# A change to a kernel

A Trainium2 kernel in raw Bass. Each change is traced through the code before it is run; then its result is given, and at the end why.

## The inputs

From the reference program:

~~~python
D_MODEL = 1024
BATCH = 1
SEQ = 2048
DEPTH = 1
DEC_BATCH = 8
DEC_SEQ = 1
PAST_LEN = 16384
PAGE_SIZE = 128
N_HEADS = 8
N_KV_HEADS = 2
HEAD_DIM = 64
Q_GROUP = N_HEADS // N_KV_HEADS
ATTN_DIM = N_HEADS * HEAD_DIM
KV_DIM = N_KV_HEADS * HEAD_DIM
WINDOW = 128
ATTN_BLOCK = WINDOW
ROPE_THETA = 10000.0
ATTN_SCALE = HEAD_DIM ** -0.5
CONV_CH = D_MODEL - ATTN_DIM
CONV_WIDTH = 31
MIX_DIM = ATTN_DIM + CONV_CH
IN_DIM = ATTN_DIM + 2 * KV_DIM + 2 * CONV_CH
N_GROUPS = 4
EXPERTS_PER_GROUP = 8
N_EXPERTS = N_GROUPS * EXPERTS_PER_GROUP
TOP_K_IN_GROUP = 2
D_FF_EXPERT = 256
DISPATCH_BLOCK = 128
LN_EPS = 1e-5
NEG_INF = -1e30
ALPHA = (2.0 * DEPTH) ** 0.25
BETA = (8.0 * DEPTH) ** -0.25
kernel_name = "hymba_swa_sink_conformer_hiermoe_step"
_drawn_inputs = setup_inputs
def setup_inputs(seed: int = 0) -> dict:
    key = jax.random.key(seed)
    ks = jax.random.split(key, 24)
    def nrm(k, shape, scale):
        return jax.random.normal(k, shape, jnp.float32) * scale
    col_scale = jnp.ones((IN_DIM,), jnp.float32).at[ATTN_DIM + KV_DIM:ATTN_DIM + 2 * KV_DIM].set(BETA)
    return {
        "x_prompt": nrm(ks[0], (BATCH, SEQ, D_MODEL), 1.0),
        "x_sample": nrm(ks[1], (DEC_BATCH, DEC_SEQ, D_MODEL), 1.0),
        "cache_k": nrm(ks[2], (DEPTH, DEC_BATCH, WINDOW, N_KV_HEADS, HEAD_DIM), 1.0),
        "cache_v": nrm(ks[3], (DEPTH, DEC_BATCH, WINDOW, N_KV_HEADS, HEAD_DIM), 0.5),
        "state_conv": nrm(ks[4], (DEPTH, DEC_BATCH, CONV_WIDTH - 1, CONV_CH), 0.5),
        "w_in": nrm(ks[5], (DEPTH, D_MODEL, IN_DIM), D_MODEL ** -0.5) * col_scale,
        "b_in": nrm(ks[6], (DEPTH, IN_DIM), 0.02),
        "sinks": nrm(ks[7], (DEPTH, N_HEADS), 1.0),
        "conv_w": nrm(ks[8], (DEPTH, CONV_WIDTH, CONV_CH), CONV_WIDTH ** -0.5),
        "conv_b": nrm(ks[9], (DEPTH, CONV_CH), 0.02),
        "ln_conv_g": 1.0 + nrm(ks[10], (DEPTH, CONV_CH), 0.05),
        "ln_conv_b": nrm(ks[11], (DEPTH, CONV_CH), 0.02),
        "w_out": nrm(ks[12], (DEPTH, MIX_DIM, D_MODEL), MIX_DIM ** -0.5) * BETA,
        "b_out": nrm(ks[13], (DEPTH, D_MODEL), 0.02),
        "ln1_g": 1.0 + nrm(ks[14], (DEPTH, D_MODEL), 0.05),
        "ln1_b": nrm(ks[15], (DEPTH, D_MODEL), 0.02),
        "w_router_group": nrm(ks[16], (DEPTH, D_MODEL, N_GROUPS), D_MODEL ** -0.5),
        "w_router_expert": nrm(ks[17], (DEPTH, D_MODEL, N_GROUPS, EXPERTS_PER_GROUP), D_MODEL ** -0.5),
        "w1": nrm(ks[18], (DEPTH, N_EXPERTS, D_MODEL, D_FF_EXPERT), D_MODEL ** -0.5),
        "w3": nrm(ks[19], (DEPTH, N_EXPERTS, D_MODEL, D_FF_EXPERT), D_MODEL ** -0.5),
        "w2": nrm(ks[20], (DEPTH, N_EXPERTS, D_FF_EXPERT, D_MODEL), D_FF_EXPERT ** -0.5) * BETA,
        "ln2_g": 1.0 + nrm(ks[21], (DEPTH, D_MODEL), 0.05),
        "ln2_b": nrm(ks[22], (DEPTH, D_MODEL), 0.02),
    }
def setup_inputs(seed=0):
    import zlib
    import numpy as np
    out = dict(_drawn_inputs(seed))
    spreads = {}
    factors = {'sinks': 59.807,
     'conv_b': 4.322,
     'ln_conv_g': 3.164,
     'ln_conv_b': 7.161,
     'ln2_b': 2.834,
     'b_out': 3.217}
    for name, (base, spread) in spreads.items():
        noise = np.random.default_rng([zlib.crc32(name.encode()), seed]).standard_normal(out[name].shape)
        drawn = base * np.exp(spread * noise) if base else spread * noise
        out[name] = __import__('jax').numpy.asarray(drawn.astype(out[name].dtype))
    for name, factor in factors.items():
        out[name] = (out[name] * factor).astype(out[name].dtype)
    return out
~~~

## The kernel

This version passes the check below. Parts that the changes do not touch are left out, as marked.

~~~python
from contextlib import ExitStack, nullcontext
import numpy as np
import concourse.bass as bass
from concourse import mybir
F32 = mybir.dt.float32
I32 = mybir.dt.int32
U32 = mybir.dt.uint32
ALU = mybir.AluOpType
ACT = mybir.ActivationFunctionType
AX = mybir.AxisListType.X
P = 128
D = 1024
# ... lines 13 to 17 left out
AD = HEADS * HD
KVD = KVH * HD
# ... lines 20 to 24 left out
NE = NG * EPG
# ... lines 26 to 34 left out
NT = SEQ // P
TOK = SEQ + DEC
PAIRS = 2 * TOK
U = P // 2
NU = (PAIRS + NE * U - 2) // U
# ... lines 40 to 45 left out
CHUNKS = 16
MAXC = -(-TOK // P)
NBT = 2 * NB
assert NBT <= P
EARLY = 4
SEEN = 11
FEWEST = (PAIRS - EARLY * U) // P + 1
UN = 6
CAP = MAXC * P
# ... lines 55 to 91 left out
def empty_slots():
    slot = np.arange(NE * CAP)
    expert = slot // CAP
    spare = TOK + slot % U + (expert + (expert == NE - 1) * (slot // U % 2)) % 4 * U
    return np.stack([spare, np.zeros(NE * CAP)], 1).astype(np.float32)
# ... lines 97 to 132 left out
def after(eng, sem, tile, per=1):
    if isinstance(tile, int) and tile < 0:
        return
    eng.wait_ge(sem, (tile + 1) * per)
SEMS = """const_in params_in wc_in0 wc_in1 wc_in2 wqkv_in w_out_in xt_in0 xt_in1 g_init ln1_in pad_in
pe_x pe_prod pair_sum d_ok a_ok xt_first c_ev sig_ok u_ok u_st ug_in toe_in0 toe_in1
pe_q q_ev kv_ev rope_q rope_k pe_T T_ev pe_scA pe_scB scA_ev scB_ev nmA_ok nmB_ok expA_ok expB_ok pA_ok pB_ok
# ... lines 140 to 142 left out
oh_ok pe_rk rk_ev slot_ok sc_out0 sc_out1 last_out s_cache s_row s_vs
# ... lines 144 to 146 left out
early_li early_ix early_xg early_pe early_act early_ve early_add
ln2_in c_in0 c_in1 c_in2 c_in3 c_in4 c_in5 c_va c_rs c_yv c_out
""".split()
def layer(nc, a, o, scratch):
    with ExitStack() as ctx:
        s = {n: ctx.enter_context(nc.semaphore(n)) for n in SEMS}
        def sb(name, cols, dt=F32, rows=P):
            return ctx.enter_context(nc.sbuf_tensor(name, [rows, cols], dt))
# ... lines 155 to 157 left out
        h_pieces, acc_dram, slots_dram, u_dram, conv_dram, at_dram = scratch
# ... lines 159 to 177 left out
        ln_g, ln_b, bx = (lnx[:, D * i:D * (i + 1)] for i in range(3))
        b_conv, b_qkv = ln_g[:, 0:2 * CH], bx[:, 0:QKV]
# ... lines 180 to 200 left out
        k_r = take(KVD)
# ... lines 202 to 206 left out
        V = [take(KVD) for _ in range(3)]
# ... lines 208 to 285 left out
        lists = take(2 * U * UN)
        list_cols = view(take(2 * U), w=2, i=2, t=32)
# ... lines 288 to 300 left out
        tick = sb("tick", 64, rows=1)
# ... lines 302 to 304 left out
        c_sum = take(NT + 1)
        c_two = take(2)
        c_sq = xgT[0].rearrange("p k t -> p (k t)")
        LANDED = ((0, 1), (1, 2), (2, 4), (4, 7), (7, 12), (12, NT + 1))
        RSTD = tuple((t, min(t + 2, NT)) for t in range(0, NT, 2)) + ((NT, NT + 1),)
        LAG = 3
        def part_of(t, parts):
            return [lo <= t < hi for lo, hi in parts].index(True)
        def landed(eng, t):
            q = part_of(t, LANDED)
            lo, hi = LANDED[q]
            eng.wait_ge(s[f"c_in{q}"], 16 * (hi - lo))
        assert FEWEST >= UN and NE * U > EARLY * U
        EARLY_PE = {"turned": (1, 2), "up": (3, 4), "turned_g": (5, 7), "down": (6, 8)}
        EARLY_ACT = {"turned": (1, 2), "sigmoid": (3, 4), "turned_g": (5, 6)}
        EARLY_VE = {"gated": (1, 2), "result": (3, 4)}
        early = smp[:, 0:4]
        early_idx = idx[:, RING + 1:RING + 3]
        done_n, done_u, done_step = smp[:, 8:8 + EARLY], smp[:, 16:17 + EARLY], smp[:, 24:24 + EARLY]
        tok_done = smp[:, 32:33]
        early_xg = [work[:, 8608:8608 + D], mixT[1].rearrange("p k t -> p (k t)")]
        early_T = [(P0[:, :], P1[:, :]), (bank_T[:, 0:512], bank_T[:, 512:])]
        early_flat = [flat_ptB, dn_copy[1][:, 0:D]]
        early_xT = [view(buf, k=KD, t=P) for buf in early_flat]
        early_up = [M1, P0]
        early_buf = [zl[:, :], dn_copy[1][:, D:2 * D]]
        e_sg, e_gs, e_gu, e_gT = ([buf[:, FF * i:FF * (i + 1)] for buf in early_buf] for i in range(4))
        early_gp = [P1[:, 0:FF], P1[:, FF:2 * FF]]
        early_dn = [(bank_S[:, 0:512], bank_S[:, 512:]), (M1[:, :], P1[:, :])]
        early_ye = [ye[:, AW * (i + 1):AW * (i + 2)] for i in range(2)]
        block = ctx.enter_context(nc.Block())
        CONV_IN = list(range(NT + 1))
        QKV_IN = [NT] + list(range(NT))
        OUT_IN = [NT] + list(range(NT))
        LOADS = CONV_IN + QKV_IN
        STEPS = NT + 3
        OUT = [PAIR[0]] + [PAIR[c % 2 == 0] for c in range(1, NT + 1)]
        SAMPLE_AT = {1: 1, 2: 2, 3: 3, 5: 4, 6: 5, 7: 6, 10: 9}
        BY_PE = (0, NT - 1, NT)
        h_parts = flat_ptB
        CHUNK_OF = [(0, 1), (2, 3)] + [(step + 2,) for step in range(2, CHUNKS - 2)]
        CHUNK_OF += [()] * (STEPS - len(CHUNK_OF))
        def rows_of(tile):
            return DEC if tile == NT else P
        def set_bank(half, i):
            at = (i % KVH) * 4 * P + (i // KVH) * 2 * P
            return (bank_S, bank_T)[half][:, at:at + 2 * P]
        def quarter_rows(q):
            return slice(32 * q, 32 * q + DEC)
# ... lines 354 to 360 stand in the diff
                return r[1]
            return (flat_ptA, flat_ptB)[load - 2] if load in (2, 3) else xT[load % 2]
        def xT_of(load):
            buf = xbuf(load)
            return view(buf, k=KD, t=P) if LOADS[load] < NT else view(buf[:, 0:KD * DEC], k=KD, t=DEC)
        def mix_of(c):
            return mixT[c % 2] if OUT_IN[c] < NT else mix_sT
        @block.sync
        def _(sp):
            def load_xT(load):
                tile = LOADS[load]
                if load == FIRST_X:
                    sp.wait_ge(s["pe_prod"], 7 * PAIRS_IN)
                elif load not in (2, 3):
                    after(sp, s["pe_x"], load - 2)
                if 4 <= load < NT + 2:
                    sp.wait_ge(s["pair_sum"], 4 * min(load // 2 - 1, PAIRS_IN))
                if tile == NT:
                    sp.dma_start(xbuf(load)[:, 0:KD * DEC], a["xt_sample"]).then_inc(x_landed(load)[0], 16)
                else:
                    sp.dma_start(xbuf(load), a["xt_prompt"][tile]).then_inc(x_landed(load)[0], 16)
            def load_w_conv(piece, k0, k1):
                src = a["w_conv"].rearrange("p (k n) -> p k n", k=KD)[:, k0:k1, :]
                sp.dma_start(w_conv[:, k0:k1, :], src).then_inc(s[f"wc_in{piece}"], 16)
            def gather_windows(t):
                sp.wait_ge(s["u_st"], 16 * (t + 1))
                for c in range(2):
                    cols = slice(c * 256, (c + 1) * 256)
                    near = u_dram[P * t:P * (t + 1), cols].rearrange("(w j) p -> j w p", j=32)
                    far = u_dram[P * t + 32:P * (t + 1) + 32, cols].rearrange("(w j) p -> j w p", j=32)
                    sp.dma_start(ug[c * SPAN:c * SPAN + 32, 4 * t:4 * t + 4, :], near).then_inc(s["ug_in"], 16)
                    sp.dma_start(ug[c * SPAN + 32:(c + 1) * SPAN, 4 * t:4 * t + 4, :],
                                 far[0:SPAN - 32]).then_inc(s["ug_in"], 16)
            def load_toe(chunk):
                after(sp, s["pe_cv"], chunk - 2)
                sp.dma_start(big[:, 22528 + 1024 * (chunk % 2):22528 + 1024 * (chunk % 2 + 1)],
                             a["toe"][chunk]).then_inc(s[f"toe_in{chunk % 2}"], 16)
            load_xT(0)
            load_w_conv(0, 0, 2)
            load_w_conv(1, 2, 6)
            load_w_conv(2, 6, KD)
            load_xT(1)
            load_xT(2)
            load_xT(3)
            sp.dma_start(u_dram[0:TAPS - 1, :], a["zeros"][0:TAPS - 1, 0:CH]).then_inc(s["pad_in"], 16)
            def bulk(i):
                if i == 3:
                    sp.dma_start(w_qkv, a["w_qkv"].rearrange("p (k n) -> p k n", k=KD)).then_inc(s["wqkv_in"], 16)
                if i == 4:
                    sp.dma_start(slots_dram, a["slots"]).then_inc(s["early_out"], 16)
                    sp.dma_start(u_dram[TAPS - 1 + SEQ:, :], a["zeros"][0:2, 0:CH]).then_inc(s["early_out"], 16)
                if 5 <= i <= 8:
                    rows, at = (h_dram, acc_dram)[i % 2], TOK + (i - 5) // 2 * P
                    sp.dma_start(rows[at:at + P, :], a["zeros"][:, 0:AW if i % 2 else D]).then_inc(s["early_out"], 16)
                if i == 9:
                    for src, dst in (("cache_k", "new_k_sample"), ("cache_v", "new_v_sample")):
                        sp.dma_start(o[dst][:, 0:WIN - 1, :], a[src][:, 1:WIN, :]).then_inc(s["early_out"], 16)
                if i > SEEN:
                    sp.dma_start(h_dram[P * (i - 1):P * i, :], a["zeros"][:, 0:D]).then_inc(s["early_out"], 16)
                if i == 10:
                    sp.dma_start(o["new_conv_sample"][:, 0:TAPS - 2, :], a["state_conv"][:, 1:TAPS - 1, :]).then_inc(s["early_out"], 16)
            for i, tile in enumerate(CONV_IN):
                if 2 <= i < NT and i % 2 == 0:
                    load_xT(i + 2)
                    if i + 3 <= NT + 1:
                        load_xT(i + 3)
                if i == NT - 2:
                    sp.wait_ge(s["pe_prod"], 7 * (PAIRS_IN - 1) + 4)
                    load_toe(0)
                    load_toe(1)
# ... lines 431 to 440 stand in the diff
                else:
                    sp.dma_start(o["new_conv_sample"][:, TAPS - 2, :], u[i % 2][0:DEC, :]).then_inc(s["s_row"], 16)
                bulk(i)
                if tile == NT - 1:
                    sp.dma_start(o["new_conv_prompt"], u[i % 2][P - TAPS + 1:P, :]).then_inc(s["last_out"], 16)
            def load_matrix(i, q, m):
                e, at = i * WR + q, q * WCOLS + 2 * D * m
                k = 2 if m == 2 else KD
                if not isinstance(e, int):
                    sp.wait_ge(s["eids_ok"], 1)
                if not isinstance(e, int) or e:
                    sp.wait_ge(s[f"w{m}_ld"], e * 16)
                src = a[("w1", "w3", "w2")[m]][bass.ds(q * EPG + i, 1)].rearrange("e (p k) n -> (e p) (k n)", k=k)
                sp.dma_start(wmem[:, at:at + 2 * D], src).then_inc(s[f"w{m}_ld"], 16)
            def load_conv(c):
                tile = OUT_IN[c]
                if tile == NT:
                    return
                after(sp, s["z_ev"], c - 2)
                sp.wait_ge(s["cvd_st0"], 64)
                if tile >= 4:
                    sp.wait_ge(s["cvd_st1"], 64)
                sp.dma_start(cn[c % 2], conv_dram[P * tile:P * (tile + 1), :]).then_inc(s[f"cn_in{c % 2}"], 16)
            def load_attn(c):
                tile = OUT_IN[c]
                if tile == NT:
                    return
                if c > 2:
                    after(sp, s["pe_o1"], c - 2)
                sp.wait_ge(s["at_st"], 16 * (tile + 1))
                sp.dma_start(mixT[c % 2][:, 0:G, :].rearrange("p g t -> p (g t)"), at_dram[tile]).then_inc(s[f"am_in{c % 2}"], 16)
            def load_x(c):
                tile = OUT_IN[c]
                after(sp, s["o1_ev"], c - 2)
                if tile == NT:
                    for q in range(4):
                        cols = slice(256 * q, 256 * (q + 1))
                        sp.dma_start(xb[0][quarter_rows(q), cols], a["x_sample"][:, cols]).then_inc(s["xr_in0"], 16)
                else:
                    sp.dma_start(xb[c % 2], a["x_prompt"][P * tile:P * (tile + 1), :]).then_inc(s[f"xr_in{c % 2}"], 16)
            def store_h(c):
                tile = OUT_IN[c]
                n = rows_of(tile)
                after(sp, s["h_ok"], c)
                sp.dma_start(h_dram[P * tile:P * tile + n, :], r[c % 2][0:n, :]).then_inc(s[f"h_out{c % 2}"], 16)
                sp.dma_start(acc_dram[P * tile:P * tile + n, 0:D], r[c % 2][0:n, :]).then_inc(s[f"h_out{c % 2}"], 16)
            def store_sum(c):
                tile = OUT_IN[c]
                n = rows_of(tile)
                after(sp, s["ro_ev"], c)
                sp.dma_start(acc_dram[P * tile:P * tile + n, D:AW], hsum[c % 2][0:n, :]).then_inc(s[f"sum_out{c % 2}"], 16)
            def reload_h(c):
                tile = OUT_IN[c]
                sp.wait_ge(s[f"h_out{c % 2}"], 32 * (c // 2 + 1))
                after(sp, s["hT_ev"], c - 1)
                src = h_dram[P * tile:P * (tile + 1), :].rearrange("(i t) c -> t i c", t=32)
                for j in range(4):
                    sp.dma_start(h_parts[32 * j:32 * (j + 1), :].rearrange("p (i c) -> p i c", i=4),
                                 src[:, :, 256 * j:256 * (j + 1)]).then_inc(s["hp_in"], 16)
            for step in range(STEPS):
                t = step - 2
                if step == NT + 2:
# ... lines 503 to 508 stand in the diff
                if step == 2:
                    sp.wait_ge(s["pe_smp"], 1)
                    sp.dma_start(Vs[0:WIN - 1], a["cache_v"][:, 1:WIN, :].rearrange("b s n -> s b n")).then_inc(s["s_vs"], 16)
                    sp.dma_start(Vs[WIN - 1:WIN], o["new_v_sample"][:, WIN - 1:WIN, :].rearrange("b s n -> s b n")
                                 ).then_inc(s["s_vs"], 16)
                if step == 1:
                    sp.wait_ge(s["kv_ev"], 1)
                    sp.dma_start(o["new_v_sample"][:, WIN - 1, :], v_s[0:DEC, :]).then_inc(s["s_row"], 16)
                    sp.wait_ge(s["rope_k"], 1)
                    sp.dma_start(o["new_k_sample"][:, WIN - 1, :], k_r[0:DEC, :]).then_inc(s["s_row"], 16)
                    sp.wait_ge(s["s_row"], 48)
                if step + 2 < NT + 1:
                    load_xT(NT + 1 + step + 2)
                for chunk in CHUNK_OF[step]:
                    if chunk + 2 < CHUNKS:
                        load_toe(chunk + 2)
                if step == 3:
                    sp.dma_start(ln_g, a["ln1_g"].partition_broadcast(P)).then_inc(s["ln1_in"], 16)
                    sp.wait_ge(s["pe_smp"], 2)
                    sp.dma_start(ln_b, a["ln1_b"].partition_broadcast(P)).then_inc(s["ln1_in"], 16)
                if CHUNKS - 1 in CHUNK_OF[step]:
                    sp.wait_ge(s["cv_ev"], CHUNKS)
                    dst = conv_dram.rearrange("(w i) (c h p) -> c h i w p", i=32, c=2, h=2)
                    for part, (lo, hi) in enumerate(((0, 16), (16, WINS))):
                        for h in range(2):
                            for c in range(2):
                                at = h * 64 + c * 32
                                sp.dma_start(dst[c, h][:, lo:hi, :], conv_sb[at:at + 32, lo:hi, :]).then_inc(s[f"cvd_st{part}"], 16)
                        if part == 0:
                            sp.wait_ge(s["pe_cv"], CHUNKS)
                            sp.dma_start(w_out, a["w_out"].rearrange("p (k n) -> p k n", k=KD)).then_inc(s["w_out_in"], 16)
                if step == NT - 1:
                    load_conv(1)
# ... lines 542 to 563 stand in the diff
                    early_lists()
                if 1 <= c <= NT - 2:
                    load_conv(c + 2)
                if c >= 3:
                    store_sum(c - 3)
                if c >= 1:
                    store_h(c - 1)
                    if c - 1 not in BY_PE:
                        reload_h(c - 1)
                if c + 2 <= NT:
                    if c >= 1:
                        load_attn(c + 2)
                    load_x(c + 2)
                if 1 <= c <= 3 * (WR - 1):
                    if c == 4:
                        sp.wait_ge(s["cvd_st1"], 64)
                    load_matrix(0, 1 + (c - 1) // 3, (c - 1) % 3)
            store_h(NT)
            for c in range(NT - 2, NT + 1):
                store_sum(c)
            sp.dma_start(ln_g, a["ln2_g"].partition_broadcast(P)).then_inc(s["ln2_in"], 16)
            sp.dma_start(ln_b, a["ln2_b"].partition_broadcast(P)).then_inc(s["ln2_in"], 16)
            def list_half(b, h):
                at = sp.value_load(block_i[0:1, bass.ds(2 * b + h + 2 * NBT, 1)], min_val=0, max_val=NE * CAP - U)
                src = slots_dram[bass.ds(at, U), :].rearrange("(a r) w -> a (r w)", a=1)
                sp.dma_start(lists[h::32, 2 * U * b:2 * U * (b + 1)], src.broadcast_to([4, 2 * U])).then_inc(s[f"tab_in{b}"], 16)
            sp.wait_ge(s["sc_out0"], 32 * (NT // 2 + 1))
            sp.wait_ge(s["sc_out1"], 32 * (NT // 2))
            sp.wait_ge(s["eids_ok"], 1)
            list_half(0, 0)
            for b in range(1, UN):
                list_half(b, 0)
                if b > 1:
                    list_half(b, 1)
            n_blocks = sp.value_load(nblk_i[0:1, :], min_val=FEWEST, max_val=NB)
            def replace(i, q):
                done = sp.value_load(cum_i[0:1, bass.ds((i - 1) * WR + q, 1)], min_val=1, max_val=NB + 1)
                sp.wait_ge(s["eids_ok"], 1)
                sp.wait_ge(s["pe_up"], done)
                for m in range(2):
                    load_matrix(i, q, m)
                sp.wait_ge(s["pe_dn"], done)
                load_matrix(i, q, 2)
            with sp.Fori(1, NE // WR) as i:
                for q in range(WR):
                    replace(i, q)
            sp.wait_ge(s["y_out0"], 16 * ((n_blocks + 1) // 2))
            sp.wait_ge(s["y_out1"], 16 * (n_blocks // 2))
            for t in range(NT + 1):
# ... lines 613 to 619 left out
            for sem, v in (("last_out", 3), ("early_out", 9 + NT - SEEN), ("s_row", 3), ("c_out", NT + 1), ("h_out0", NT + 2),
# ... lines 621 to 623 left out
        def _(pe):
            mm, tr = nc.tensor.matmul, nc.tensor.transpose
            def conv_in(i):
# ... lines 627 to 634 left out
                last.then_inc(s["pe_x"], 1)
            def sample_in():
# ... lines 637 to 641 left out
                for k in range(KD):
# ... lines 643 to 645 left out
                    for q in range(4):
                        bank, (tokens, weights) = ((CA[0], value), (CG[0], gate))[q // 2]
                        cols = slice(256 * (q % 2), 256 * (q % 2 + 1))
                        last = mm(bank[quarter_rows(q), cols], tokens, weights[:, cols], start=(k == 0), stop=(k == KD - 1))
                last.then_inc(s["pe_x"], 1)
            def product(dst, lhs, rhs, first, final, freed=0):
                for k in range(KD // 2):
                    last = mm(dst, lhs[:, k, :], rhs[:, k, :], start=(first and k == 0), stop=(final and k == KD // 2 - 1),
                              skip_group_check=not first)
                    if k == 0 and freed:
                        last.then_inc(s["pe_x"], freed)
# ... lines 657 to 685 left out
            def project_in(dst, load, c0, c1, sem):
                lhs, n = xT_of(load), rows_of(LOADS[load])
# ... lines 688 to 690 left out
            def project_sample(load):
                lhs = xT_of(load)
# ... lines 693 to 696 left out
                last.then_inc(s["pe_x"], 1)
            def turn_qk(t):
                after(pe, s["rope_q"], t + 1)
                after(pe, s["rope_k"], t + 1)
# ... lines 701 to 703 left out
                tr(bank_S[:, AD:AD + P], k_r, ident).then_inc(s["pe_T"], 1)
# ... lines 705 to 716 left out
            def values(t, half, pt):
                pt4 = pt.rearrange("p (g kv) w t -> p g kv w t", kv=KVH)
                for w in range(2):
                    key_tile = t if w == t % 2 else t - 1
                    for kv in range(KVH):
                        last = mm(M0[kv * HD:(kv + 1) * HD, half * 2 * P:(half + 1) * 2 * P],
                                  V[key_tile % 3][:, kv * HD:(kv + 1) * HD], pt4[:, :, kv, w, :],
# ... lines 724 to 740 left out
            def sample_piece(step):
                if step == 1:
                    pe.wait_ge(s["s_cache"], 48)
                    pe.wait_ge(s["rope_q"], 1)
                    pe.wait_ge(s["rope_k"], 1)
# ... lines 746 to 751 left out
                    tr(M0[:, 96:96 + DEC], k_r[0:DEC, :], ident[0:DEC, 0:DEC])
# ... lines 753 to 758 left out
                elif step == 2:
                    pe.wait_ge(s["sA_ev"], 1)
                    after(pe, s["scB_ev"], step - 2)
                    for b in range(DEC):
                        for kv in range(KVH):
                            half = slice(kv * HD, (kv + 1) * HD)
# ... lines 765 to 844 left out
            def early_product(p, k0, k1):
                if k0 == 0:
                    pe.wait_ge(s["early_act"], EARLY_ACT["turned"][p])
                    for m in range(2):
                        pe.wait_ge(s[f"w{m}_ld"], 16 * EARLY)
                for k in range(k0, k1):
                    for h in range(2):
                        at = (2 * p + h) * WCOLS
                        both = view(wmem[:, at:at + 2 * KD * FF], m=2, k=KD, f=FF)[:, :, k, :]
                        dst = early_up[p][h * U:(h + 1) * U, :].rearrange("p (m f) -> p m f", m=2)
                        last = mm(dst, early_xT[p][:, k, h * U:(h + 1) * U], both, start=(k == 0), stop=(k == KD - 1))
# ... lines 856 to 862 left out
            def early_down(p):
                pe.wait_ge(s["early_act"], EARLY_ACT["turned_g"][p])
                pe.wait_ge(s["w2_ld"], 16 * EARLY)
                for half in range(2):
                    for k in range(2):
                        for h in range(2):
                            at = (2 * p + h) * WCOLS + 2 * KD * FF + k * D + half * 512
                            last = mm(early_dn[p][half][h * U:(h + 1) * U, :], view(e_gT[p], k=2, t=P)[:, k, h * U:(h + 1) * U],
# ... lines 871 to 874 left out
            for step in range(STEPS):
                t = step - 2
                I, S, VB = step <= NT, 0 <= t < NT, 0 <= t - 1 < NT
                load = NT + 1 + step
                chunks = CHUNK_OF[step]
                if len(chunks) == 1:
                    conv_part(chunks[0], 0)
                if S:
# ... lines 883 to 888 left out
                if S:
# ... lines 890 to 892 left out
                if step == 0:
                    pe.wait_ge(*x_landed(load))
                    project_sample(load)
                elif I:
                    pe.wait_ge(*x_landed(load))
# ... lines 898 to 901 left out
                    project_in(P0, load, 0, AD, s["pe_q"])
                if step == 1:
                    for chunk in CHUNK_OF[0]:
# ... lines 905 to 910 left out
                if I and step:
                    if step > 1:
                        after(pe, s["kv_ev"], step - 1)
                    project_in(P1, load, AD, QKV, s["pe_x"])
                if step == NT + 1:
                    after(pe, s["q_ev"], NT)
                    after(pe, s["kv_ev"], NT)
# ... lines 918 to 921 left out
                if S:
# ... lines 923 to 934 left out
                if S:
# ... lines 936 to 941 left out
                    after(pe, s["kv_ev"], t + 1)
# ... lines 943 to 997 left out
            def up(b, j, part):
# ... lines 999 to 1007 left out
                lower, upper = (UP[j][h * U:(h + 1) * U, :].rearrange("p (m f) -> p m f", m=2) for h in range(2))
                for k in range(part * KD // 2, (part + 1) * KD // 2):
                    mm(lower, xgT[j][:, k, 0:U], both[:, k], start=(k == 0), stop=(k == KD - 1))
                    last = mm(upper, xgT[j][:, k, U:P], w_up[:, k], start=(k == 0), stop=(k == KD - 1))
# ... lines 1012 to 1018 left out
            def down(b, side):
# ... lines 1020 to 1026 left out
                for half in range(2):
                    cols = slice(half * 512, (half + 1) * 512)
                    for k in range(2):
                        mm(bank_S[0:U, cols], gT[:, k, 0:U], wmem[:, bass.ds(off + 2 * KD * FF + k * D + half * 512, 512)],
                           start=(k == 0), stop=(k == 1))
                        last = mm(bank_S[U:P, cols], gT[:, k, U:P], w_dn[side][:, k, cols], start=(k == 0), stop=(k == 1))
# ... lines 1033 to 1058 left out
        def _(act):
            fn = nc.scalar.activation
            act.wait_ge(s["wc_in1"], 16)
            for dst, src in ((b_conv, a["b_in"][:, QKV:].partition_broadcast(P)),
                             (b_qkv, a["b_in"][:, 0:QKV].partition_broadcast(P)), (cw.rearrange("p c j -> p (c j)"), a["cw"]),
                             (nsink[:, :], a["sinks_set"].partition_broadcast(P)), (wr[:, :], a["wr"])):
# ... lines 1065 to 1111 left out
                elif step == 5:
                    act.wait_ge(s["pe_smp"], 5)
                    o_v = M0[:, 256:256 + 64].rearrange("p (b kv g) -> p kv g b", b=DEC, kv=KVH)
                    fn(mix_sT[0:HD, 0:G], o_v[0:HD, 0], ACT.Copy)
                    fn(mix_sT[HD:P, 0:G], o_v[HD:P, 1], ACT.Copy).then_inc(s["sB_ev"], 1)
                elif step == 6:
                    act.wait_ge(s["pe_smp"], 6)
                    fn(cn[0][0:DEC, :], M0[0:DEC, :], ACT.Copy).then_inc(s["sB_ev"], 1)
            def normal_conv(c):
                n = rows_of(OUT_IN[c])
                after(act, s["cnm_ok"], c)
                after(act, s["pe_z"], c - 2)
                fn(z[c % 2][0:n, :], cn[c % 2][0:n, :], ACT.Identity, bias=cnm[c % 2][0:n, :],
                   scale=crs[c % 2][0:n, :]).then_inc(s["z_ev"], 1)
            def swish_conv(c):
                n = rows_of(OUT_IN[c])
                after(act, s["zl_ok"], c)
                fn(zsig[:, :, 0:n], zlin[:, :, 0:n], ACT.Sigmoid).then_inc(s["zs_ok"], 1)
            def scale_h(c):
                n = rows_of(OUT_IN[c])
                after(act, s["dg_ok"], c)
                after(act, s["lrs_ok"], c)
                fn(r[c % 2][0:n, :], r[c % 2][0:n, :], ACT.Copy, scale=lrs[0:n, :]).then_inc(s["lz_ok"], 1)
            def gate_exps(c):
                n = rows_of(OUT_IN[c])
                after(act, s["ro_nm"], c)
                fn(eg4[0:n, :], lg8[0:n, 0:NG], ACT.Exp, bias=ngm[0:n, :], scale=1.0, accum_out=gsum[0:n, :]).then_inc(s["ro_e1"], 1)
                after(act, s["ro_d"], c)
                fn(re2[0:n, :], rd[0:n, :], ACT.Exp).then_inc(s["ro_e2"], 1)
            def turned_h(c):
                n = rows_of(OUT_IN[c])
                after(act, s["pe_hT"], BY_PE.index(c))
                after(act, s["pe_ro"], c - 1)
                fn(hT[:, :, 0:n], T8[:, :, 0:n], ACT.Copy).then_inc(s["hT_ev"], 1)
            def early_turned(p):
                act.wait_ge(s["early_pe"], EARLY_PE["turned"][p])
                for half in range(2):
                    last = fn(early_flat[p][:, 512 * half:512 * (half + 1)], early_T[p][half], ACT.Copy)
                last.then_inc(s["early_act"], 1)
            def early_turned_g(p):
                act.wait_ge(s["early_pe"], EARLY_PE["turned_g"][p])
                fn(e_gT[p], early_gp[p], ACT.Copy).then_inc(s["early_act"], 1)
            for step in range(STEPS):
                t = step - 2
                S, VB = 0 <= t < NT, 0 <= t - 1 < NT
                if S:
                    after(act, s["pe_T"], t)
                    if t == 0:
                        act.wait_ge(s["g_init"], 1)
                    fn(qT.rearrange("p g t -> p (g t)"), bank_S[:, 0:AD], ACT.Copy)
# ... lines 1162 to 1175 stand in the diff
                    sample_piece(SAMPLE_AT[step])
                if step == 9:
                    normal_conv(0)
                if step == 11:
                    swish_conv(0)
                if S:
                    after(act, s["pe_fA"], t)
                    fn(ptA.rearrange("p i w t -> p (i w t)"), bank_T[:, :], ACT.Copy).then_inc(s["ptA_ev"], 1)
                if step == NT + 1:
                    swish_conv(1)
                for chunk in CHUNK_OF[step]:
                    after(act, s["pe_cv"], chunk)
                    fn(conv_sb[:, :, chunk * 8:chunk * 8 + 8], M1[:, :].rearrange("p (j w) -> p w j", j=8),
                       ACT.Copy).then_inc(s["cv_ev"], 1)
                if S:
                    after(act, s["pe_fB"], t)
                    fn(ptB.rearrange("p i w t -> p (i w t)"), bank_S[:, :], ACT.Copy).then_inc(s["ptB_ev"], 1)
                if step == NT:
                    normal_conv(1)
            for c in range(NT + 3):
                if 0 <= c - 1 < NT:
                    scale_h(c - 1)
                if 3 <= c + 2 <= NT:
                    normal_conv(c + 2)
                if 2 <= c + 1 <= NT:
                    swish_conv(c + 1)
                if 0 <= c - 2 and c - 1 != NT:
                    gate_exps(c - 2)
                if c - 1 in BY_PE:
                    turned_h(c - 1)
                if c - 1 == NT - 1:
                    after(act, s["hT_ev"], NT - 2)
                    early_turned(0)
                if c - 1 == NT:
                    early_turned(1)
                    gate_exps(c - 2)
            after(act, s["mix_ok"], NT)
            for p in range(2):
                act.wait_ge(s["early_pe"], EARLY_PE["up"][p])
                fn(e_sg[p], early_up[p][:, 0:FF], ACT.Sigmoid).then_inc(s["early_act"], 1)
            early_turned_g(0)
            act.wait_ge(s["sc_out0"], 32 * (NT // 2 + 1))
            act.wait_ge(s["sc_out1"], 32 * (NT // 2))
            act.wait_ge(s["eids_ok"], 1)
            def slots(b, j6, halves=(0, 1)):
                after(act, s["tab_ok"], b - UN)
                for h in halves:
                    at = act.value_load(block_i[0:1, bass.ds(2 * b + h + 2 * NBT, 1)], min_val=0, max_val=NE * CAP - U)
                    src = slots_dram[bass.ds(at, U), :].rearrange("(a r) w -> a (r w)", a=1)
                    act.dma_start(lists[h::32, 2 * U * j6:2 * U * (j6 + 1)],
                                  src.broadcast_to([4, 2 * U])).then_inc(s[f"tab_in{j6}"], 16)
# ... lines 1227 to 1241 left out
            def copy_up(b, parts):
# ... lines 1243 to 1245 left out
                for part in parts:
# ... lines 1247 to 1250 left out
                    ks = slice(part * KD // 2, (part + 1) * KD // 2)
# ... lines 1252 to 1300 left out
        def _(v):
# ... lines 1302 to 1314 left out
            def evict_in(i):
                n, b = rows_of(CONV_IN[i]), i % 2
                after(v, s["pe_x"], i)
# ... lines 1318 to 1320 left out
            def evict_sample():
                b = NT % 2
                after(v, s["pe_x"], NT)
                for q in (2, 3):
                    rows, cols = quarter_rows(q), slice(256 * (q - 2), 256 * (q - 1))
                    tt(cgb[b][0:DEC, cols], CG[b][rows, cols], b_conv[rows, 256 * q:256 * (q + 1)], ALU.add)
                after(v, s["u_st"], NT - 2, per=16)
                for q in (0, 1):
                    rows, cols = quarter_rows(q), slice(256 * q, 256 * (q + 1))
                    last = tt(u[b][0:DEC, cols], CA[b][rows, cols], b_conv[rows, cols], ALU.add)
# ... lines 1331 to 1394 left out
            def rotate(dst, c0, heads, tile):
                n = rows_of(tile)
                cs = C["rope"][0:n, tile * 2 * HALF:(tile + 1) * 2 * HALF].rearrange("p (w i) -> p w i", w=2)
                cols = slice(c0, c0 + heads * HD)
# ... lines 1399 to 1453 left out
            def add_half(c, half):
                n, b = rows_of(OUT_IN[c]), c % 2
                cols = slice(512 * half, 512 * (half + 1))
# ... lines 1457 to 1469 left out
                else:
                    for q in (2 * half, 2 * half + 1):
                        rows = quarter_rows(q)
                        cols = slice(256 * q, 256 * (q + 1))
                        last = stt(r[b][0:n, cols], xb[b][rows, cols], ALPHA, P1[rows, 0:256], ALU.mult, ALU.add)
# ... lines 1475 to 1530 left out
            def route_gate(c):
# ... lines 1532 to 1540 left out
                after(v, s[f"sc_out{b}"], c // 2 - 1, per=32)
# ... lines 1542 to 1550 left out
            def route_slot(c):
# ... lines 1552 to 1556 left out
                stt(slot_i[b][0:n, :], e2s[b][0:n, :], float(CAP), r2s[0:n, :], ALU.mult, ALU.add).then_inc(s["slot_ok"], 1)
            for step in range(STEPS):
                t = step - 2
                I, S = step <= NT, 0 <= t < NT
                tile = QKV_IN[step] if I else None
                n = rows_of(tile)
                if S:
# ... lines 1564 to 1566 left out
                    if not CHUNK_OF[step]:
                        softmax_norm(1, smB, s["expB_ok"], s["pB_ok"], t)
                if I:
                    if tile == NT:
                        after(v, s["pe_x"], NT + 1)
                        part = QKV // 4
                        for q in range(4):
                            rows, lo, hi = quarter_rows(q), q * part, min((q + 1) * part, AD + KVD)
                            last = tt(qk[0:n, lo:hi], M0[rows, 0:hi - lo], b_qkv[rows, lo:hi], ALU.add)
# ... lines 1576 to 1582 left out
                    if S:
# ... lines 1584 to 1597 left out
                if S and CHUNK_OF[step]:
                    softmax_norm(1, smB, s["expB_ok"], s["pB_ok"], t)
                if I:
                    after(v, s["pe_x"], NT + 1 + step)
                    if tile == NT:
                        rows = quarter_rows(3)
                        tt(v_s[0:n, :], M0[rows, part - KVD:part], b_qkv[rows, AD + KVD:], ALU.add).then_inc(s["kv_ev"], 1)
                    else:
                        tt(qk[0:n, AD:], P1[0:n, 0:KVD], b_qkv[0:n, AD:AD + KVD], ALU.add)
                        tt(V[tile % 3][0:n, :], P1[0:n, KVD:2 * KVD], b_qkv[0:n, AD + KVD:], ALU.add).then_inc(s["kv_ev"], 1)
# ... lines 1608 to 1610 left out
                    rotate(k_r, AD, KVH, tile).then_inc(s["rope_k"], 1)
# ... lines 1612 to 1615 left out
            v.wait_ge(s["ln1_in"], 48)
# ... lines 1617 to 1619 left out
            for c in range(NT + 4):
                if 0 <= c - 2 < NT and c - 2 not in BY_PE:
                    flip_h(c - 2)
                if 0 <= c - 3 < NT - 1:
                    route_count(c - 3)
                    if c - 3 == SEEN:
                        v.drain()
                        ts(done_n, counts[:, 0:EARLY], float(U), None, ALU.min)
                    route_slot(c - 3)
                    if c - 3 == SEEN:
                        ts(done_u[:, 0:EARLY], done_n, 1.0 / U, None, ALU.mult)
                        v.drain()
                        tt(done_step, done_u[:, 1:EARLY + 1], done_u[:, 0:EARLY], ALU.subtract)
# ... lines 1633 to 1659 left out
            def early_result(p):
                v.wait_ge(s["early_pe"], EARLY_PE["down"][p])
                for half in range(2):
                    last = ts(early_ye[p][:, 512 * half:512 * (half + 1)], early_dn[p][half], early[:, 2 * p + 1:2 * p + 2], 0.0,
# ... lines 1664 to 1668 left out
            tt(counts[:, 0:EARLY], counts[:, 0:EARLY], done_n, ALU.subtract)
# ... lines 1670 to 1672 left out
            ts(ceil_i[:, :], counts[:, :], 1.0, U - 1.0, ALU.max, ALU.add)
            v.drain()
            stt(slot_i[NT % 2][0:n, :], e2s[NT % 2][0:n, :], float(CAP), r2s[0:n, :], ALU.mult, ALU.add).then_inc(s["slot_ok"], 1)
# ... lines 1676 to 1683 left out
            tt(nblk[0:NBT, 0:EARLY], nblk[0:NBT, 0:EARLY], done_step[0:NBT, :], ALU.subtract)
# ... lines 1685 to 1697 left out
            ts(block_q[0:NBT, 2:3], at_e[0:NBT, :], float(U), None, ALU.mult).then_inc(s["tab_build"], 1)
# ... lines 1699 to 1713 left out
            def listed(b, j, j6, n, added=None):
# ... lines 1715 to 1717 left out
                raw = view(lists[:, 2 * U * j6:2 * U * (j6 + 1)], i=2, t=32, w=2).rearrange("p i t w -> p w i t")
# ... lines 1719 to 1796 left out
        def _(g):
            gtt, gts, gcp = nc.gpsimd.tensor_tensor, nc.gpsimd.tensor_scalar, nc.gpsimd.tensor_copy
            g.memset(tick[:, :], 0.0)
            g.memset(V[2], 0.0)
# ... lines 1801 to 1860 left out
            def bias_x(c):
                b = c % 2
                g.wait_ge(s[f"xr_in{b}"], 16 * (c // 2 + 1) + 48 * (1 - b))
                gtt(xb[b], xb[b], bx, ALU.add).then_inc(s["xb_ok"], 1)
            def scatter(c):
                n, b = rows_of(OUT_IN[c]), c % 2
                if c == 0:
                    g.wait_ge(s["early_out"], 16 * (9 + NT - SEEN))
                after(g, s["slot_ok"], c)
                for k in range(2):
                    g.indirect_dma_start(slots_dram, bass.IndirectOffsetOnAxis(ap=slot_i[b][0:n, k:k + 1], axis=0),
                                         slot_v[b][0:n, 2 * k:2 * k + 2], None).then_inc(s[f"sc_out{b}"], 16)
# ... lines 1873 to 1876 left out
            def early_gather(p):
                if p == 0:
                    g.wait_ge(s["early_li"], 16 * EARLY)
                    gcp(early_idx[:, :], early[:, 0::2]).then_inc(s["early_ix"], 1)
                    g.wait_ge(s["early_ix"], 1)
                    for b in range(2):
                        g.wait_ge(s[f"h_out{b}"], 32 * (SEEN // 2 + 1))
# ... lines 1884 to 1891 left out
            g.wait_ge(s["ln1_in"], 48)
            gts(bx, bx, 1.0 / ALPHA, None, ALU.mult)
            g.drain()
            bias_x(0)
            for c in range(NT + 4):
# ... lines 1897 to 1900 left out
                if c == SEEN + 4:
# ... lines 1902 to 1961 left out
INS = {
# ... lines 1963 to 1965 left out
    "b_out": (1, D), "ln1_g": (1, D), "ln1_b": (1, D), "w_router_group": (D, NG), "w_router_expert": (D, NE),
    "w1": (NE, D, FF), "w3": (NE, D, FF), "w2": (NE, FF, D), "ln2_g": (1, D), "ln2_b": (1, D),
}
OUTS = {
    "y_prompt": ((SEQ, D), (1, SEQ, D)), "y_sample": ((DEC, D), (DEC, 1, D)),
    "new_k_prompt": ((WIN, KVD), (1, 1, WIN, KVH, HD)), "new_v_prompt": ((WIN, KVD), (1, 1, WIN, KVH, HD)),
# ... lines 1972 to 1976 left out
def kernel(**inputs):
# ... lines 1978 to 1985 left out
    h_dram = nc.dram_tensor("h_rows", (4 * (TOK + 2 * P), D // 4), F32, kind="Internal").ap()
    acc_dram = nc.dram_tensor("sum_rows", (TOK + 2 * P, AW), F32, kind="Internal").ap()
    slots_dram = nc.dram_tensor("slot_rows", (NE * CAP, 2), F32, kind="Internal").ap()
    u_dram = nc.dram_tensor("u_rows", (SEQ + 32, CH), F32, kind="Internal").ap()
    conv_dram = nc.dram_tensor("conv_rows", (SEQ, CH), F32, kind="Internal").ap()
    at_dram = nc.dram_tensor("attn_cols", (NT, P, AD), F32, kind="Internal").ap()
    layer(nc, a, o, (h_dram, acc_dram, slots_dram, u_dram, conv_dram, at_dram))
    got = run_bass_kernel_spmd(nc, [arrays], core_ids=[0]).results[0]
    return tuple(got[f"out_{name}"].reshape(shape) for name, (_, shape) in OUTS.items())
~~~

## The check

Each version is built for the chip and then run in the instruction-level simulator with its race detector on. The run must end, and the outputs must be finite and agree with the reference within bounds. A version can fail by a data race, a semaphore race, a deadlock, NaN or inf, wrong values, a read of memory that it has not written, or a refusal by the build. The simulator fills memory that was never written with NaN and refuses most reads of bytes that still belong to an earlier tile. The race detector takes semaphore waits and drains, with what follows from them, as order. Queue order serves between TensorE's matmuls and transposes, except in the row-tile case below; on another engine it does not order a compute instruction's write after an earlier compute instruction's read, whatever the distance. It also counts as data races, when nothing orders them, two engines on one PSUM bank and 32-partition quadrant, reads included; two matmuls from different row tiles of one tiling mode into one bank and quadrant; and two Pool instructions in which different Q7 cores both read or both write the same 16 partitions, the cores being counted from each operand's start partition. A wait on an engine's compute instruction covers its earlier compute instructions. Most reads of SBUF or PSUM bytes last written under another tensor's name are refused, padding included.

## Change 1, to the kernel above

~~~diff
--- before.py
+++ after.py
@@ -354,7 +354,9 @@
         def x_landed(load):
             if load in (2, 3):
                 return s["xt_first"], 32
-            return s[f"xt_in{load % 2}"], 16 * (load // 2 + (load < 2))
+            if load == FIRST_X:
+                return s["xt_first"], 48
+            return s[f"xt_in{load % 2}"], 16 * (load // 2 + (load < 2) - (load > FIRST_X and load % 2 == 0))
         FIRST_X = NT + 2
         def xbuf(load):
             if load == FIRST_X:
@@ -431,10 +433,10 @@
                 if i == 1:
                     sp.wait_ge(s["g_init"], 1)
                     sp.wait_ge(s["pad_in"], 16)
+                if i == NT - 1:
+                    load_xT(FIRST_X)
                 if i >= 1:
                     gather_windows(i - 1)
-                if i == NT - 1:
-                    load_xT(FIRST_X)
                 after(sp, s["u_ok"], i)
                 if tile < NT:
                     sp.dma_start(u_dram[TAPS - 1 + P * tile:TAPS - 1 + P * (tile + 1), :], u[i % 2]).then_inc(s["u_st"], 16)
@@ -503,6 +505,22 @@
                     sp.wait_ge(s["last_out"], 48)
                     after(sp, s["pe_T"], NT - 1)
                     load_x(1)
+                if step == NT + 1:
+                    after(sp, s["rope_k"], NT)
+                    sp.dma_start(o["new_k_prompt"], k_r).then_inc(s["last_out"], 16)
+                    after(sp, s["kv_ev"], NT)
+                    sp.dma_start(o["new_v_prompt"], V[(NT - 1) % 3]).then_inc(s["last_out"], 16)
+                    sp.dma_start(bx, a["b_out"].partition_broadcast(P)).then_inc(s["ln1_in"], 16)
+                    load_x(0)
+                    after(sp, s["pe_x"], 2 * NT + 1)
+                    load_attn(1)
+                    load_attn(2)
+            def early_lists():
+                for b in range(2):
+                    sp.wait_ge(s[f"sc_out{b}"], 32 * (SEEN // 2 + 1))
+                for e in range(EARLY):
+                    rows = slice(U * (e % 2), U * (e % 2 + 1))
+                    sp.dma_start(early[rows, 2 * (e // 2):2 * (e // 2 + 1)], slots_dram[e * CAP:e * CAP + U, :]).then_inc(s["early_li"], 16)
                 if 0 <= t - 1:
                     after(sp, s["at_ev"], t - 1)
                     sp.dma_start(at_dram[t - 1], at_sb).then_inc(s["at_st"], 16)
@@ -542,22 +560,6 @@
                     load_conv(2)
                 if NT - 1 <= step <= NT + 1:
                     load_matrix(0, 0, step - (NT - 1))
-                if step == NT + 1:
-                    after(sp, s["rope_k"], NT)
-                    sp.dma_start(o["new_k_prompt"], k_r).then_inc(s["last_out"], 16)
-                    after(sp, s["kv_ev"], NT)
-                    sp.dma_start(o["new_v_prompt"], V[(NT - 1) % 3]).then_inc(s["last_out"], 16)
-                    sp.dma_start(bx, a["b_out"].partition_broadcast(P)).then_inc(s["ln1_in"], 16)
-                    load_x(0)
-                    after(sp, s["pe_x"], 2 * NT + 1)
-                    load_attn(1)
-                    load_attn(2)
-            def early_lists():
-                for b in range(2):
-                    sp.wait_ge(s[f"sc_out{b}"], 32 * (SEEN // 2 + 1))
-                for e in range(EARLY):
-                    rows = slice(U * (e % 2), U * (e % 2 + 1))
-                    sp.dma_start(early[rows, 2 * (e // 2):2 * (e // 2 + 1)], slots_dram[e * CAP:e * CAP + U, :]).then_inc(s["early_li"], 16)
             sp.wait_ge(s["early_out"], 16 * (9 + NT - SEEN))
             for c in range(NT + 1):
                 if c == SEEN + 4:
@@ -1162,14 +1164,14 @@
                     fn(kT2[:, (t % 2) * P:(t % 2 + 1) * P], bank_S[:, AD:AD + P], ACT.Copy).then_inc(s["T_ev"], 1)
                 if step == NT + 2:
                     normal_conv(2)
-                if S and step >= NT:
+                if S and not CHUNK_OF[step]:
                     exps(smA, 0, s["nmA_ok"], s["expA_ok"], t)
                     exps(smB, G, s["nmB_ok"], s["expB_ok"], t)
                 if VB:
                     after(act, s["pe_vB"], t - 1)
                     after(act, s["at_st"], t - 2, per=16)
                     fn(at_sb, M0[:, :], ACT.Copy).then_inc(s["at_ev"], 1)
-                if S and step < NT:
+                if S and CHUNK_OF[step]:
                     exps(smA, 0, s["nmA_ok"], s["expA_ok"], t)
                     exps(smB, G, s["nmB_ok"], s["expB_ok"], t)
                 if step in SAMPLE_AT and step < 10:
~~~

### Trace

1. Hunks in order.
- Hunk 1, `x_landed`: load `FIRST_X` (18) now counts on `xt_first` at 48; even loads above 18 wait one step lower on `xt_in0`.
- Hunk 2: `load_xT(FIRST_X)` moves ahead of `gather_windows(i - 1)` at i = 15; touches `pe_prod`, `u_st`, `ug_in`, `r[1]`.
- Hunks 3 and 4: the `step == NT + 1` block and the header and body of `early_lists` move up. The lines from `if 0 <= t - 1:` to `load_matrix(0, 0, step - (NT - 1))` keep their indent of 16 and now follow the new `def`.
- Hunk 5: the ScalarE `exps` order is chosen by `CHUNK_OF[step]` rather than `step >= NT`.

2. Hunk 1 counts, with NT = 16. `xt_first` gets 16 each from loads 2, 3 and 18, total 48. On `xt_in0`, load 0 waits 16, load 4 waits 32, load 16 waits 128. Load 18 has left this semaphore, so load 20 is the ninth increment: 16·(10 − 1) = 144, which matches. Load 32 waits 16·15 = 240, the fifteenth. Odd loads are unchanged. Can load 18 fill the wait at 32? It is issued after `sp.wait_ge(s["pe_prod"], 7 * PAIRS_IN)`, which follows the products of the early pairs; the TensorE wait at 32 is among the lines left out. `FIRST_X` is assigned after the `def` but before any call, so the name resolves.

3. Hunk 2. `load_xT(FIRST_X)` keeps its `pe_prod` wait and its `pair_sum` condition is false (18 < 18 fails). `gather_windows(14)` keeps its `u_st` wait at 240 and now also comes after the `pe_prod` wait. The TensorE product lines are left out, so a cycle through `ug_in` is not shown.

4. Hunk 3, scope. `def early_lists():` stands at indent 12, the level of `for step in range(STEPS):`, so the loop ends there. The loop body is now only the `step == NT + 2` branch and the `step == NT + 1` branch. Everything below at indent 16 belongs to `early_lists`: the `at_dram` stores (`at_st`), the `Vs` loads (`s_vs`), the `s_row` stores, `load_xT(NT + 1 + step + 2)`, `load_toe`, the `ln_g` and `ln_b` loads, the `conv_dram` stores, `w_out`, `load_conv`, `load_matrix(0, 0, ...)`.

5. Does tracing fail in Python? `early_lists` is called once, at c = 15, with the closure's final step = 18 and t = 16. It assigns `e`, `rows`, `dst`, `part`, `h`, `c`, `at` locally and only reads `step` and `t`. `0 <= 15` emits the store of `at_dram[15]`, a valid index of 16. `step + 2 < NT + 1` is 20 < 17, false. `CHUNK_OF` has 2 + 12 entries padded to 19, so `CHUNK_OF[18]` is `()`. `NT - 1 <= step <= NT + 1` is false for 18. The condition above `load_conv(2)`, `step == NT - 1`, is false for 18 too. The printed lines give no exception and no illegal operand; the lost instructions are simply never emitted.

6. Sync queue by hand. The `CONV_IN` loop issues loads 0 to 3, then for i = 2, 4, …, 14 loads 4 to 17, then load 18. Loads 19 to 33 came from `load_xT(NT + 1 + step + 2)` for steps 0 to 14, and none is emitted now. Steps 0 to 16 of the loop emit nothing. At step 17 the first instruction is `after(sp, s["rope_k"], NT)`, a wait for `rope_k` ≥ 17.

7. TensorE by hand. Step 0 uses load 17 and step 1 load 18, both issued. Step 2 runs `pe.wait_ge(*x_landed(load))` with load = 19, which is `xt_in1` ≥ 16·9 = 144. The increments come from loads 1, 5, 7, 9, 11, 13, 15, 17: eight, total 128. The wait is never met, and missing `load_toe(2)` can only stop TensorE sooner.

8. VectorE at step 2 runs `after(v, s["pe_x"], NT + 1 + step)`, `pe_x` ≥ 20, which needs TensorE's `project_in(P1, load, AD, QKV, s["pe_x"])` of step 2. So `rope_k` stops at 2 at most, and the sync queue waits for 17 for ever. No engine can release this chain of waits.

9. Does an earlier fault come before the stall? The removed DMAs each have a reader wait, such as `x_landed`, `at_st`, `ln1_in` ≥ 48, `cvd_st0`, `w{m}_ld`. Removing the increments blocks those readers. The waits on `s_vs` and `toe_in` are among the lines left out. The removed sync waits on `kv_ev`, `rope_k`, `s_row` and `pe_smp` guarded DMAs removed with them.

10. Hunk 5. `CHUNK_OF` is empty from step 14, so steps 14 and 15 now run `exps` before the `at_sb` copy, in line with VectorE's `if not CHUNK_OF[step]`. Those steps lie beyond the stall at step 2.

11. Weighing. The counts of hunk 1 close, and hunks 2 and 5 show no fault before step 2. The missing load 19 stalls TensorE on every schedule, 128 against 144, and the sync queue stalls on `rope_k`. A race in the unprinted first stage is possible but not shown. The forecast is a deadlock.

Verdict before the run: it deadlocks (chance of passing: 1 in 100).

### Result

The version deadlocked.

~~~text
DeadlockException: Deadlock detected!
simulate(): machine quiescent with 10 timeline(s) still parked — deadlock:
  The program has branches, so an instruction said to be still to come may never run.
  Core 0: PE is stuck at I-1422 (EventSemaphore, just before kernel.py:738): toe_in0 (Sem123) is 16 and must be >= 32. Everything found on this core that adds to it has run; SP I-210 (DMACopy, kernel.py:398) is the last in program order.
  Core 0: DVE is stuck at I-12922 (TensorTensor, kernel.py:1402): s_row (Sem197) is 16 and must be >= 48. Everything found on this core that adds to it has run; SP I-237 (DMACopy, kernel.py:444) is the last in program order.
  Core 0: ACT is stuck at I-5998 (Activation, kernel.py:1190): pe_cv (Sem149) is 2 and must be >= 3. PE I-1438 (Matmult, kernel.py:738) would add 1, but comes 16 instructions after I-1422, where PE is stuck; 13 more instructions would add to it.
  Core 0: SP is stuck at I-240 (DMACopy, kernel.py:510): rope_k (Sem129) is 1 and must be >= 17. DVE I-12926 (TensorTensor, kernel.py:1408) would add 1, but comes 4 instructions after I-12922, where DVE is stuck; 15 more instructions would add to it.
  Core 0: PL is stuck at I-16087 (TensorS
~~~

## Trying a fix

Step 4 found it: `early_lists` swallowed the loop's tail. The lost `load_toe(2)` leaves `toe_in0` at 16 of 32 for PE; lost `new_k_sample` and `new_v_sample` stores leave `s_row` at 16 of 48 for DVE. ACT (`pe_cv`) and SP (`rope_k`) follow; PL's line is cut.

~~~diff
--- before.py
+++ after.py
@@ -516,10 +516,4 @@
                     load_attn(1)
                     load_attn(2)
-            def early_lists():
-                for b in range(2):
-                    sp.wait_ge(s[f"sc_out{b}"], 32 * (SEEN // 2 + 1))
-                for e in range(EARLY):
-                    rows = slice(U * (e % 2), U * (e % 2 + 1))
-                    sp.dma_start(early[rows, 2 * (e // 2):2 * (e // 2 + 1)], slots_dram[e * CAP:e * CAP + U, :]).then_inc(s["early_li"], 16)
                 if 0 <= t - 1:
                     after(sp, s["at_ev"], t - 1)
@@ -561,4 +555,10 @@
                 if NT - 1 <= step <= NT + 1:
                     load_matrix(0, 0, step - (NT - 1))
+            def early_lists():
+                for b in range(2):
+                    sp.wait_ge(s[f"sc_out{b}"], 32 * (SEEN // 2 + 1))
+                for e in range(EARLY):
+                    rows = slice(U * (e % 2), U * (e % 2 + 1))
+                    sp.dma_start(early[rows, 2 * (e // 2):2 * (e // 2 + 1)], slots_dram[e * CAP:e * CAP + U, :]).then_inc(s["early_li"], 16)
             sp.wait_ge(s["early_out"], 16 * (9 + NT - SEEN))
             for c in range(NT + 1):
~~~

The tail returns to every step, so `toe_in0`, `s_row`, `at_st` and the loads from 19 on are fed again. The `step == NT + 1` block stays ahead of the `at_dram` store, so `load_x(0)` and `load_attn(1)` lose the wait for `at_ev` of tile 14. If `xb[0]` or `mixT` shares space with late attention buffers, a race appears; the buffer layout is left out. The semaphore counts close, which makes a pass more likely than not. Chance of passing: 71 in 100.

The patched version passed the check.

The run confirms that restoring the lost DMAs removes the deadlock and that the race which the forecast allowed for does not show; the patched version was not run on a chip. The patch cures the fault. Against change 1 it takes back only the new place of `early_lists`, and the waits that return with the loop's tail are those of the kernel before the change: the `step == NT + 1` block stays early. No run tested that block's new place, the `xt_first` count, the earlier `load_xT(FIRST_X)` or the `exps` order alone.

## Why change 1 failed

The rule comes from the code: `def early_lists():` stands at the indent of `for step in range(STEPS):`, so it ends that loop, and what follows at indent 16 is traced only when the function is called. In the earlier kernel the `def` came below the whole loop body, which kept every line of it inside the loop.

A chip would hang as well (not run): the increments are absent from the program, and the Trainium skill, "Debugging Trainium Hangs", names unsatisfiable semaphore waits as a cause of hangs.

The trace in hindsight. Step 4 decided it. Step 6 is false in "The `CONV_IN` loop issues loads 0 to 3": those four stand before that loop, which does not change the counts. Step 11 is false in "The missing load 19 stalls TensorE on every schedule": TensorE stops earlier, on `toe_in0`, and never reaches that wait. The count of 128 against 144 is right, and step 7 allowed for `load_toe(2)` stopping TensorE sooner. In step 8 the bound on `rope_k` holds, but VectorE stops on `s_row`, a wait in left-out lines, before the `pe_x` wait. Step 10 is off in "the stall at step 2": with `rope_k` at 1, VectorE stops in step 1 of its loop, though steps 14 and 15 still lie beyond the stall. Steps 2, 3 and 9 rested on left-out lines. The patched version keeps the `xt_first` count, the earlier `load_xT(FIRST_X)` and the `exps` order, and its pass settles the doubts of steps 2 and 3 for the simulator only.

To carry over. When a block is moved inside a loop that emits an engine's instructions, check whether a `def` or other dedented line travelled with it and closed the loop early. Then list the semaphore increments that fell out of the loop and count each against its wait, in the waiting engine's program order.
